# A change to a kernel

A Trainium2 kernel in Tile. Each change is traced through the code before it is run; then its result is given, and at the end why.

## The inputs

From the reference program:

~~~python
D_MODEL = 1024
BATCH = 1
SEQ = 1024
DEPTH = 1
DEC_BATCH = 8
DEC_SEQ = 1
PAST_LEN = 512
PAGE_SIZE = 128
D_MIX = D_MODEL
HEAD_DIM = 64
D_NSA = D_MIX // 2
N_HEADS = D_NSA // HEAD_DIM
N_KV = 2
GROUP = N_HEADS // N_KV
D_KV = 2 * N_KV * HEAD_DIM
CMP_BLOCK = 64
N_SELECT = 16
WINDOW = 512
Q_BLOCK = 64
D_POOL = D_MIX // 4
POOL_WINDOWS = (2, 4, 8, 16)
N_POOL_GROUPS = 4
POOL_GROUP_DIM = D_POOL // N_POOL_GROUPS
POOL_MAX = 16
D_GMLP = D_MIX - D_NSA - D_POOL
N_GMLP_GROUPS = 4
GMLP_GROUP_DIM = D_GMLP // N_GMLP_GROUPS
CHUNK = 128
D_IN = 2 * D_NSA + 3 * D_KV + 3 * N_HEADS + 2 * D_POOL + 3 * D_GMLP
EPS = 1e-6
NEG_INF = -1e30
SEL_FORCED = 1e4
SEL_INVALID = -1e4
kernel_name = 'hymba_nsa_pool_gmlp_step'
_first_inputs = setup_inputs
_narrow_inputs = setup_inputs
~~~

The reference program's inputs, by name, type and shape:

~~~text
x_prompt: float32 [1, 1024, 1024]
x_sample: float32 [8, 1, 1024]
cache_kv_cmp: float32 [1, 40, 128, 2, 2, 64]
cache_kv_sel: float32 [1, 40, 128, 2, 2, 64]
cache_kv_win: float32 [1, 8, 512, 2, 2, 64]
state_pool: float32 [1, 8, 15, 256]
page_table: int32 [8, 4]
norm_pre: float32 [1, 1024]
w_in: float32 [1, 1024, 3096]
cmp_pe: float32 [1, 2, 64, 64]
cmp_w1: float32 [1, 2, 64, 64]
cmp_w2: float32 [1, 2, 64, 64]
pool_w: float32 [1, 4, 64, 64]
pool_scale: float32 [1, 256]
gmlp_norm: float32 [1, 256]
gmlp_ws: float32 [1, 4, 128, 128]
gmlp_bs: float32 [1, 4, 128]
w_out: float32 [1, 1024, 1024]
norm_post: float32 [1, 1024]
~~~

## The kernel

This version passes the check below. Parts that the changes do not touch are left out, as marked.

~~~python
from contextlib import ExitStack
from inspect import isgeneratorfunction
import numpy as np
import concourse.bass as bass
import concourse.tile as tile
from concourse import mybir
from concourse._compat import with_exitstack
F32 = mybir.dt.float32
F16 = mybir.dt.float16
I32 = mybir.dt.int32
AF = mybir.ActivationFunctionType
ALU = mybir.AluOpType
AX = mybir.AxisListType
NT = 1032
CH = 344
NEG = -1e30
EPS = 1e-6
SLOTS = [(k, g) for g in range(4) for k in range(2)]
(G_KSK, G_KWK, G_KSV, G_KWV, G_Q, G_KCK, G_KCV, G_ZC0, G_U0, G_ZC1, G_U1,
 G_PIN0, G_ZB0, G_PIN1, G_ZB1, G_V0, G_ZA) = (0, 1, 2, 3, 4, 8, 9, 10, 11, 12, 13, 14, 15, 16, 17, 18, 19)
CP = {}
CT = {}
CE = {}
CD = {}
def _lay(table, items):
    o = 0
    for name, n in items:
        table[name] = (o, n)
        o += n
    return o
NCT = _lay(CT, [("ts", 1024), ("tw", 640)])
NCP = _lay(CP, [("tc", 128), ("mc", 128), ("sl", 8), ("bm", 8),
                ("cnt", 32), ("qsc", 4)])
# ... lines 34 to 40 stand in the diff
    nc = tc.nc
    V, S, G, Y = nc.vector, nc.scalar, nc.gpsimd, nc.sync
    PS = bass.MemoryType.PSUM
    fp = ctx.enter_context(tc.tile_pool(name="fp", bufs=2, space=PS))
    sp = ctx.enter_context(tc.tile_pool(name="sp", bufs=2, space=PS))
    op = ctx.enter_context(tc.tile_pool(name="op", bufs=2, space=PS))
    C = tc.alloc_tile_pool(name="C", bufs=1, side="left")
    W = tc.alloc_tile_pool(name="W", bufs=1, side="left")
    X = tc.alloc_tile_pool(name="X", bufs=1, side="left")
    RW = tc.alloc_tile_pool(name="RW", bufs=1, side="right")
    D = tc.alloc_tile_pool(name="D", bufs=1, side="right")
    ctx.enter_context(tc.manual_schedule())
    def mm(out, l, r, st, en):
        nc.tensor.matmul(out, lhsT=l, rhs=r, start=st, stop=en)
    bg = []
    posts = []
    hold = {}
    def bg_step():
        for g in list(bg):
            try:
                next(g)
            except StopIteration:
                bg.remove(g)
    def run_post(p):
        r = p() if p is not None else None
        if r is not None:
            bg.append(r)
            if not isgeneratorfunction(p):
                return
            try:
                next(r)
            except StopIteration:
                bg.remove(r)
    def flush():
        while posts:
            run_post(posts.pop(0))
    def need(*keys):
        n = 0
        while any(k not in hold for k in keys):
            flush()
            bg_step()
            n += 1
            assert n < 60, keys
    live = [0]
    now = [0.0]
    pool = [0.0]
    def later(us):
        pool[0] = max(pool[0], now[0]) + us
        return pool[0]
    def until(t):
        while now[0] < t:
            yield
    def busy(n=1):
        return "attn" in hold and live[0] + n > 5
    def grab(n=1):
        live[0] += n
    def wait(*keys):
        while any(k not in hold for k in keys):
            yield 0, None
    def settle():
        n = 0
        flush()
        while bg:
            bg_step()
            flush()
            n += 1
            assert n < 60
    def chunk(gen):
        r = next(gen, None)
        if r is None:
            return None
        flush()
        if r[1] is not None:
            posts.append(r[1])
        now[0] += r[0]
        return r[0]
    def drain(gen):
        while chunk(gen) is not None:
            pass
    cpt = C.tile([128, NCP], F32, name="cpt")
# ... lines 121 to 172 left out
        return W.tile(shape or [128, NT], dt, tag="t32", name=name, bufs=5)
# ... lines 174 to 191 left out
    def split_w(gi):
        raw = raws.pop(gi)
# ... lines 194 to 220 left out
    def sq_x(k):
        x = xraw.pop(k)
# ... lines 223 to 248 left out
    def nxt_load():
        if dloads:
            kind, b = dloads.pop(0)
# ... lines 252 to 318 left out
    p2 = op.tile([128, 512], F32, tag="o", name="p2")
    pq = op.tile([128, 512], F32, tag="o", name="pq")
    for k in range(4):
        t_mms(p2[:, :CH], ws2, 0, k, k == 0, False)
# ... lines 323 to 336 left out
    for k in range(4, 8):
        t_mms(p2[:, :CH], ws2, 0, k, False, k == 7)
# ... lines 339 to 380 left out
    order = [G_KSV, G_KWV, G_V0, "vg", G_Q, G_Q + 1, G_Q + 2, G_Q + 3, G_KCK, G_KCV,
             G_ZA, G_ZA + 1, G_ZA + 2, G_ZA + 3,
             G_ZC0, G_U0, G_ZC1, G_U1, G_PIN1, G_ZB1, G_PIN0, G_ZB0]
# ... lines 384 to 390 left out
    def tgroup(gi, scale, post, pre=None):
        while busy(2):
            yield 0, None
        grab()
        prefetch(gi)
        ws = wsp[gi]
        t = t32(f"t{gi}")
        for c in range(3):
            if c == 0 and pre is not None:
                evac(t, pre, c, scale)
                continue
            ps = fp.tile([128, 512], F32, tag="f", name=f"ps{gi}_{c}")[:, :CH]
            for k in range(8):
                t_mms(ps, ws, c, k, k == 0, k == 7)
            def done(c=c, ps=ps):
                evac(t, ps, c, scale)
                if c == 2:
                    return post(t)
            yield 3.5, done
# ... lines 410 to 430 left out
    def prep(kind, b):
        x = draw.pop((kind, b))
# ... lines 433 to 436 left out
    def dec_cmp():
# ... lines 438 to 441 left out
        for b in range(8):
# ... lines 443 to 446 left out
            hl = chl.pop(("c", b))
# ... lines 448 to 499 left out
    def cmp_attn(bt):
        yield from wait("kvc", "invg")
        while busy(3):
            yield 0, None
        grab(2)
        ps = fp.tile([128, 512], F32, tag="f", name=f"sc{bt}")
        for t4 in range(4):
            i = bt * 4 + t4
            for s in range(8):
                o = ps[:, t4 * 128 + s * 16:t4 * 128 + s * 16 + 16]
                mm(o, qa[:, i, s], kca[:, 0, s % 2], True, False)
                mm(o, qa[:, i, s], kca[:, 1, s % 2], False, True)
        def done():
            B4 = [128, 4, 8, 16]
            t = t32(f"ct{bt}", B4)
            tab = ccp("tc").rearrange("p (i n) -> p i n", n=16)[:, bt * 4:bt * 4 + 4]
            mk = ccp("mc").rearrange("p (i n) -> p i n", n=16)[:, bt * 4:bt * 4 + 4]
            tf = t.rearrange("p i s n -> p (i s) n")
            m = W.tile([128, 32], F32, tag="cm", name=f"cm{bt}", bufs=1)
            m3 = m.rearrange("p (i s) -> p i s", s=8)
            mb = m.unsqueeze(2).to_broadcast([128, 32, 16])
            V.tensor_tensor(t, ps.rearrange("p (i s n) -> p i s n", s=8, n=16),
                            tab.unsqueeze(2).to_broadcast(B4), ALU.add)
            yield
            V.tensor_reduce(m, tf, AX.X, ALU.max)
            V.tensor_tensor(tf, tf, mb, ALU.subtract)
            tq = t.rearrange("p i s n -> p i (s n)")
            V.tensor_tensor(t, t, ccp("sl").unsqueeze(1).unsqueeze(3).to_broadcast(B4), ALU.mult)
            S.activation(tq, tq, AF.Exp)
            yield
            V.tensor_tensor(t, t, mk.unsqueeze(2).to_broadcast(B4), ALU.mult)
            V.tensor_reduce(m, tf, AX.X, ALU.add)
            V.tensor_scalar(m, m, 1e-30, None, ALU.max)
            V.tensor_tensor(m3, m3, invg[:, bt * 4:bt * 4 + 4, :, 0], ALU.mult)
            V.reciprocal(m, m)
            V.tensor_tensor(tf, tf, mb, ALU.mult)
            hl = t32(f"chl{bt}", [128, 2, 512], F16)
            tt = t.rearrange("p i s n -> p (i s n)")
            S.activation(hl[:, 0], tt, AF.Copy)
            yield
            V.tensor_tensor(hl[:, 1], tt, hl[:, 0], ALU.subtract)
            Y.dma_start_transpose(out=pct[:, bt * 8:bt * 8 + 8], in_=hl.rearrange("p h c -> p (h c)"))
            hold[f"pct{bt}"] = 1
            grab(-2)
        yield 1.7, done
# ... lines 545 to 584 left out
    def dec_k():
        st = sp.tile([128, 2, 8, 4, 16], F32, tag="s", name="st")
        for b in range(8):
# ... lines 588 to 591 left out
            hl = chl.pop(("k", b))
# ... lines 593 to 607 left out
    def dec_soft():
# ... lines 609 to 638 left out
        s2 = sp.tile([128, 1024], F32, tag="s", name="s2")
        for br in range(2):
            o = s2[br * 64:br * 64 + 64, 512:520]
# ... lines 642 to 644 left out
        for j in range(4):
            nc.tensor.transpose(s2[:, j * 128:j * 128 + 128], sts[:, j].rearrange("p b h -> p (b h)"), cce("ident"))
        def done_b():
            pd = D.tile([128, 640], F32, tag="th", name="pd", bufs=1)
            V.tensor_tensor_reduce(pd[:, 0:520], s2[:, 0:520], cce("td"), cce("nsl"), 3e38, ALU.add, ALU.min,
# ... lines 650 to 684 left out
    def dec_v():
# ... lines 686 to 688 left out
        for b in range(8):
            if b < 7:
                prep("v", b + 1)
            hl = chl.pop(("v", b))
            if b == 0:
# ... lines 694 to 697 left out
                p2 = pcd[:, 0]
                mm(od[:, 0], vcd[:, 0], p2, False, False)
                mm(od[:, 0], vcd[0:64, 1], p2[0:64], False, False)
# ... lines 701 to 780 left out
    def vnorm():
        big = yza_t.pop("v")
# ... lines 783 to 805 left out
    def zagroup(c):
# ... lines 807 to 825 left out
        yield from half(1)
# ... lines 827 to 830 left out
            V.scalar_tensor_tensor(zt[:, 0], ps[:, 0:8], 1.0 / 64, R[:, 1024:NT], ALU.mult, ALU.mult)
            S.activation(zt[:, 1], zt[:, 0], AF.Tanh, scale=0.5)
            yield
            V.scalar_tensor_tensor(yzd[:, c], zt[:, 1], 1.0, zt[:, 0], ALU.add, ALU.mult)
            hold[f"zd{c}"] = 1
        yield 0.65, done_d
        yield from half(0)
    def dec_mix():
        need("zd0", "zd1", "zd2", "zd3")
        t = yzd
        for k in range(2):
            a = k * 64
            V.tensor_tensor(t[a:a + 64], oda[a:a + 64].rearrange("p (b k g) -> p k g b", k=2, g=4)[:, k],
                            yzd[a:a + 64], ALU.mult)
        V.tensor_scalar(t, t, 2.0 ** -11, None, ALU.mult)
        hilo(md[:, 0], md[:, 1], t)
        yield 0, None
    def post_silu(nm):
        def f(t):
            while busy():
                yield
            grab()
            y = t32(f"y{nm}")
            S.activation(y, t, AF.Tanh, scale=0.5)
            yield
            if nm[1] == "b":
                V.scalar_tensor_tensor(y, y, 1.0, t, ALU.add, ALU.mult)
            else:
                G.tensor_scalar(y, y, 1.0, None, ALU.add)
                G.tensor_tensor(y, y, t, ALU.mult)
                yield from until(later(4.0))
            grab(-1)
            yield
            hold[nm] = y
        return f
    def post_u(f2):
        def f(t):
            while f"zc{f2}" not in hold:
                yield
            G.tensor_tensor(t, t, hold.pop(f"zc{f2}"), ALU.mult)
            grab(-1)
            yield from until(later(2.3))
            hold[f"w{f2}"] = t
        return f
    def gmlp(f2):
        yield from wait("vn", f"w{f2}")
        while busy():
            yield 0, None
        grab()
        yc = t32(f"yc{f2}")
        def fin():
            V.tensor_scalar(yc[:, 1024:NT], vnd[:, f2], ccd("ws0")[:, f2:f2 + 1], ccd("bs0")[:, f2:f2 + 1],
                            ALU.mult, ALU.add)
            G.tensor_tensor(yc, yc, hold.pop(f"w{f2}"), ALU.mult)
            grab(-1)
            yield from until(later(2.3))
            yield
            S.activation(mxg[:, f2, 0], yc, AF.Copy)
            G.tensor_tensor(mxg[:, f2, 1], yc, mxg[:, f2, 0], ALU.subtract)
            grab(-1)
            yield from until(later(3.3))
            hold[f"mxg{f2}"] = 1
        for h in range(2):
            ps = fp.tile([128, 4, 128], F32, tag="f", name=f"gp{f2}{h}")
            for n4 in range(4):
                n = h * 4 + n4
                for g2 in range(2):
                    g = f2 * 2 + g2
                    o = ps[g2 * 64:g2 * 64 + 64, n4]
                    l0, l1 = vnh[:, 0, n, g * 64:g * 64 + 64], vnh[:, 1, n, g * 64:g * 64 + 64]
                    w0, w1 = wst[:, 0, g * 128:g * 128 + 128], wst[:, 1, g * 128:g * 128 + 128]
                    mm(o, l0, w0, True, False)
                    mm(o, l1, w0, False, False)
                    mm(o, l0, w1, False, True)
            def done(h=h, ps=ps):
                y4 = yc[:, h * 512:h * 512 + 512].rearrange("p (n i) -> p n i", i=128)
                V.scalar_tensor_tensor(y4, ps, 1.0 / 64, bst[:, f2].unsqueeze(1).to_broadcast([128, 4, 128]),
                                       ALU.mult, ALU.add)
                if h == 1:
                    return fin()
            yield 1.4, done
    def post_pin(f2):
        def f(t):
            while "mxg0" not in hold or "mxg1" not in hold:
                yield
            if "mx" not in hold:
                hold["mx"] = C.tile([128, 2, 2, NT], F16, tag="mxp", name="mxp")
            hl = hold["mx"][:, f2]
            dsh = W.tile([128, 8, 16], F32, tag="dsh", name=f"dsh{f2}", bufs=1)
            Y.dma_start(dsh[:, :, 0:15], A["stT"][f2])
            G.dma_start(A["o_pp"][f2], t[:, 1009:1024])
            for h in range(2):
                while busy():
                    yield
                grab()
                ab = t32(f"ab{f2}{h}", [128, 2, 528])
                a, b = ab[:, 0], ab[:, 1]
                if h == 0:
                    G.memset(ab[:, :, 0:16], 0.0)
                    G.tensor_copy(a[:, 16:17], t[:, 0:1])
                    G.tensor_tensor(a[:, 17:528], t[:, 1:512], t[:, 0:511], ALU.add)
                else:
                    G.tensor_tensor(a[:, 2:528], t[:, 498:1024], t[:, 497:1023], ALU.add)
                if f2 == 0:
                    G.tensor_tensor(b[64:128, 16:528], a[64:128, 16:528], a[64:128, 14:526], ALU.add)
                else:
                    l4, l8 = (16, 16) if h == 0 else (4, 8)
                    G.tensor_tensor(b[:, l4:528], a[:, l4:528], a[:, l4 - 2:526], ALU.add)
                    G.tensor_tensor(a[:, l8:528], b[:, l8:528], b[:, l8 - 4:524], ALU.add)
                    G.tensor_tensor(b[64:128, 16:528], a[64:128, 16:528], a[64:128, 8:520], ALU.add)
                yield from until(later(4.8 if f2 else 2.4))
                df = a[:, 16:528]
                c = slice(h * 512, h * 512 + 512)
                for k in range(2):
                    r = slice(k * 64, k * 64 + 64)
                    w = (2, 4, 8, 16)[f2 * 2 + k]
                    src = (a, b)[k]
                    n0 = 0
                    if h == 0:
                        n0 = 16
                        V.tensor_tensor(df[r, 0:16], src[r, 16:32], ccp("cnt")[r, f2 * 16:f2 * 16 + 16], ALU.mult)
                        V.tensor_tensor(df[r, 0:16], df[r, 0:16], t[r, 0:16], ALU.subtract)
                    V.scalar_tensor_tensor(df[r, n0:], src[r, 16 + n0:528], 1.0 / w, t[r, h * 512 + n0:h * 512 + 512],
                                           ALU.mult, ALU.subtract)
                S.activation(hl[:, 0, c], df, AF.Copy)
                if h == 1:
                    dd = W.tile([128, 2, 8], F32, tag="sd", name=f"sd{f2}", bufs=1)
                    V.tensor_copy(dsh[:, :, 15], t[:, 1024:NT])
                    G.dma_start(A["o_ps"][f2], dsh[:, :, 1:16])
                    for k in range(2):
                        r = slice(k * 64, k * 64 + 64)
                        w = (2, 4, 8, 16)[f2 * 2 + k]
                        V.tensor_reduce(dd[r, 0], dsh[r, :, 16 - w:16], AX.X, ALU.add)
                        V.scalar_tensor_tensor(dd[r, 1], dd[r, 0], 1.0 / w, t[r, 1024:NT], ALU.mult, ALU.subtract)
                    S.activation(hl[:, 0, 1024:NT], dd[:, 1], AF.Copy)
                yield
                G.tensor_tensor(hl[:, 1, c], df, hl[:, 0, c], ALU.subtract)
                tend = later(1.2)
                grab(-1)
            V.tensor_tensor(hl[:, 1, 1024:NT], dd[:, 1], hl[:, 0, 1024:NT], ALU.subtract)
            grab(-1)
            yield from until(tend)
            hold[f"dh{f2}"] = 1
        return f
    def poolmm(f2):
        yield from wait(f"dh{f2}", f"zb{f2}")
        mxp = hold["mx"]
        hl = mxp[:, f2]
        y = hold.pop(f"zb{f2}")
        w = wpl[:, :, f2 * 128:f2 * 128 + 128]
        def fin():
            S.activation(mxp[:, f2, 0], y, AF.Copy)
            G.tensor_tensor(mxp[:, f2, 1], y, mxp[:, f2, 0], ALU.subtract)
            grab(-1)
            yield from until(later(3.3))
            hold[f"mxp{f2}"] = 1
        for c in range(3):
            ps = fp.tile([128, 512], F32, tag="f", name=f"pp{f2}{c}")[:, :CH]
            c0 = c * CH
            mm(ps, w[:, 0], hl[:, 0, c0:c0 + CH], True, False)
            mm(ps, w[:, 0], hl[:, 1, c0:c0 + CH], False, False)
            mm(ps, w[:, 1], hl[:, 0, c0:c0 + CH], False, True)
            def done(c=c, c0=c0, ps=ps):
                V.scalar_tensor_tensor(y[:, c0:c0 + CH], ps, psc2[:, f2:f2 + 1], y[:, c0:c0 + CH],
                                       ALU.mult, ALU.mult)
                if c == 2:
                    return fin()
            yield 0.45, done
    qs = ccp("qsc")
    def weave(main, side, per):
        owed = 0.0
        while True:
            c = chunk(main)
            if c is None:
                return
            bg_step()
            owed += c
            while side and owed >= per:
                owed -= per
                if chunk(side[0]) is None:
                    side.pop(0)
                    continue
                bg_step()
    def group_q(g):
        return tgroup(G_Q + g, qs[:, g:g + 1], lambda t: post_q(g, t))
    side = [dec_cmp()]
    weave(tgroup(G_KSV, 1.0 / 64, lambda t: post_v(0, t), pre=p2[:, :CH]), side, PARAM["p0"])
    weave(tgroup(G_KWV, 1.0 / 64, lambda t: post_v(1, t)), side, PARAM["p0"])
    weave(vgroup(), side, PARAM["p0"])
    side.append(dec_gates())
    for g in range(4):
        weave(group_q(g), side, PARAM["p1"])
    flush()
    dec_q()
    side += [dec_k(), dec_soft()]
    weave(tgroup(G_KCK, 1.0 / 64, lambda t: post_kc(0, t)), side, PARAM["p2"])
    weave(tgroup(G_KCV, 1.0 / 64, lambda t: post_kc(1, t)), side, PARAM["p2"])
    side += [prompt_cmp(), dec_v()]
    Y.dma_start(ctt, A["ct"])
    for c in range(4):
        weave(zagroup(c), side, PARAM["p3"])
    while side:
        drain(side.pop(0))
    settle()
    D.release()
    AT = tc.alloc_tile_pool(name="AT", bufs=1, side="right", reuse_waits="tile")
    outp = {}
    live[0] = 0
    hold["attn"] = 1
    def spans(i):
        n = min(i + 1, 5)
        return (0, i + 1, 0), (1, n, i + 1)
    def qk(u):
        i, s0, nh = u
        nt = i + 1 + min(i + 1, 5)
        P = AT.tile([128, nh, nt * 128], F32, tag="P", name=f"P{i}_{s0}", bufs=2)
        sm = AT.tile([128, nh, 4], F32, tag="sm", name=f"sm{i}_{s0}", bufs=4)
        for h in range(nh):
            s = s0 + h
            k = s % 2
            r = slice(k * 64, k * 64 + 64)
            slope = 2.0 ** -(SLOTS[s][0] * 4 + SLOTS[s][1] + 1)
            ps = None
            banks = []
            for br, n, o in spans(i):
                T = n * 128
                if ps is None or n > 4 or i > 3:
# ... lines 1058 to 1066 left out
                banks.append((ps, z))
            for (br, n, o), (ps, z) in zip(spans(i), banks):
# ... lines 1069 to 1080 left out
        H = AT.tile([128, 2, nh, nt * 128], F16, tag="H", name=f"H{i}_{s0}", bufs=2)
# ... lines 1082 to 1098 left out
    def pv(u, pt):
        i, s0, nh = u
        nt = i + 1 + min(i + 1, 5)
        if s0 % 4 == 0:
            obank[i, s0 // 4] = op.tile([128, 512], F32, tag="o", name=f"O{i}_{s0 // 4}")
# ... lines 1104 to 1124 left out
    def combine(i, h):
        ob = obank.pop((i, h)).rearrange("p (s h d) -> p s h d", h=2, d=64)
# ... lines 1127 to 1143 left out
    def open_out():
        X.release()
        outp["O"] = tc.alloc_tile_pool(name="O", bufs=1, side="left", reuse_waits="tile")
        outp["gpb"] = outp["O"].tile([128, 1024], F32, name="gpb")
        bg.append(split_wo())
        yield 0.1, None
    def early_wo():
        load_wo(0)
        yield 0.1, None
# ... lines 1153 to 1155 left out
    def load_wo(q, pool=None):
        f = forder[q]
        if pool is None:
# ... lines 1159 to 1163 left out
        wot[f] = now[0] + 5.0
        G.dma_start(wor[f], A["wo"][f])
    def split_wo():
        todo = list(range(1, 8))
        def more():
            while todo and sum(free):
                if free[0]:
                    free[0] = 0
                    load_wo(todo.pop(0))
                elif busy():
                    return
                else:
                    free[1] -= 1
                    grab()
                    load_wo(todo.pop(0), W)
        free = [0, 2]
        more()
        for q, f in enumerate(forder):
            while f not in wor or now[0] < wot[f]:
                yield
                more()
            raw = wor.pop(f)
            w = outp["O"].tile([128, 2, 1024], F16, name=f"wo{f}")
            S.activation(w[:, 0], raw, AF.Copy, scale=64.0)
            V.scalar_tensor_tensor(w[:, 1], raw, 64.0, w[:, 0], ALU.mult, ALU.subtract)
            if f in wow:
                grab(-1)
                free[1] += 1
            else:
                free[0] = 1
            more()
            if q == 1:
                Y.dma_start(outp["gpb"], A["gpb"])
            outp[f] = w
            if q % 2:
                yield
                for x in forder[q - 1:q + 1]:
                    wo[x] = outp[x]
    def mixl(f, hl, i):
        if f < 4:
            return hold[f"ma{i}"][:, hl * 4 + f]
        t = hold["mx"] if f < 6 else mxg
        return t[:, (f - 4) % 2, hl, i * 128:i * 128 + 128]
    def outproj(i):
        O = outp["O"]
        xr = O.tile([128, 1024], F32, tag="xr", name=f"xr{i}", bufs=1)
        Y.dma_start(xr, A["xn"][i * 128:(i + 1) * 128])
        sq = O.tile([128, 4], F32, tag="sq", name=f"sq{i}", bufs=2)
        rows = {}
        while busy():
            yield 0, None
        grab()
        def fin():
            o32 = rows[0]
            G.tensor_tensor(sq[:, 2:3], sq[:, 0:1], sq[:, 1:2], ALU.add)
            G.tensor_scalar(sq[:, 2:3], sq[:, 2:3], 1.0 / 1024, 4096 * EPS, ALU.mult, ALU.add)
            G.tensor_tensor(sq[:, 3:4], sq[:, 2:3], nhalf[:, 0:1], ALU.pow)
            yield
            V.scalar_tensor_tensor(o32, o32, sq[:, 3:4], xr, ALU.mult, ALU.add)
            Y.dma_start(A["o_y"][i * 128:(i + 1) * 128], o32)
            grab(-1)
        for n in range(2):
            ps = fp.tile([128, 512], F32, tag="f", name=f"op{i}{n}")
            c = slice(n * 512, n * 512 + 512)
            for q, f in enumerate(forder):
                while f not in wo:
                    yield 0, None
                yield from wait(("mxg0", "mxg1", "mxp1", "mxp0")[q] if q < 4 else f"ma{i}")
                mm(ps, mixl(f, 0, i), wo[f][:, 0, c], q == 0, False)
                mm(ps, mixl(f, 0, i), wo[f][:, 1, c], False, False)
                mm(ps, mixl(f, 1, i), wo[f][:, 0, c], False, q == 7)
                if q < 7 and (q == 3 or len(wo) < 8):
                    yield (0.65 if len(wo) < 8 else 2.6), None
            def done(n=n, c=c, ps=ps):
                if n == 0:
                    rows[0] = t32(f"o32{i}", [128, 1024])
                o32 = rows[0]
                S.activation(o32[:, c], ps, AF.Square, accum_out=sq[:, n:n + 1])
                V.tensor_tensor(o32[:, c], ps, outp["gpb"][:, c], ALU.mult)
                if n == 1:
# ... lines 1244 to 1251 stand in the diff
        for dt in range(8):
            o = ps[:, dt * 8:dt * 8 + 8]
            for f in range(8):
                if f < 4:
                    r = md[:, 0, f], md[:, 1, f]
                else:
                    t = hold["mx"] if f < 6 else mxg
                    r = t[:, (f - 4) % 2, 0, 1024:NT], t[:, (f - 4) % 2, 1, 1024:NT]
                w = wo[f][:, :, dt * 128:dt * 128 + 128]
                mm(o, w[:, 0], r[0], f == 0, False)
                mm(o, w[:, 0], r[1], False, False)
                mm(o, w[:, 1], r[0], False, f == 7)
            if dt == 3:
                yield 2.6, None
        o32 = O.tile([128, 8, 8], F32, name="do32")
        both = W.tile([128, 2, 64], F32, tag="dsh", name="dsq", bufs=1)
        sq = both[:, 0]
        xsd = both[:, 1].rearrange("p (a b) -> p a b", a=8)
        Y.dma_start(xsd, A["xTs"])
        def done():
            S.activation(sq, ps[:, 0:64], AF.Square)
            V.tensor_copy(o32.rearrange("p a b -> p (a b)"), ps[:, 0:64])
            hold["dsq"] = 1
        yield 2.6, done
        yield from wait("dsq")
        ps2 = fp.tile([128, 512], F32, tag="f", name="dops2")
        mm(ps2[:, 0:64], one1, sq, True, True)
        def fin():
            r = O.tile([128, 8], F32, name="dor")
            V.tensor_reduce(r, ps2[:, 0:64].rearrange("p (d b) -> p b d", b=8), AX.X, ALU.add)
            V.tensor_scalar(r, r, 1.0 / 1024, 4096 * EPS, ALU.mult, ALU.add)
            G.tensor_tensor(r, r, nhalf[:, 0:8], ALU.pow)
            yield
            V.tensor_tensor(o32, o32, r.unsqueeze(1).to_broadcast([128, 8, 8]), ALU.mult)
            V.tensor_tensor(o32, o32, ccd("gpost").unsqueeze(2).to_broadcast([128, 8, 8]), ALU.mult)
            V.tensor_tensor(o32, o32, xsd, ALU.add)
            Y.dma_start(A["o_yd"], o32)
        yield 0.2, fin
    units = []
    for i in range(7, -1, -1):
# ... lines 1292 to 1325 stand in the diff
    G.dma_start(A["o_kww"], A["cwin"])
    for st in range(n + 3):
        t0 = now[0]
        flush()
        u = units[st - 1] if 1 <= st <= n else None
        if u is not None:
            P, sm = pend[u]
            H = norm_a(u, P, sm)
        if st < n:
            pend[units[st]] = qk(units[st])
        if u is not None:
# ... lines 1337 to 1348 stand in the diff
            pv(v, pend.pop(v))
            e = v[1] + v[2]
            if e % 4 == 0:
# ... lines 1352 to 1361 stand in the diff
def _consts():
    f = np.float32
    p = np.arange(128)[:, None]
    cp = np.zeros((128, NCP), f)
    ce = np.zeros((128, NCE), f)
    ct = np.zeros((128, NCT), f)
    def put(t, lay, name, v):
        o, n = lay[name]
        t[:, o:o + n] = np.asarray(v, f).reshape(-1, n) if np.ndim(v) else v
    j = np.arange(1024)[None, :]
    d = p - (j - 896)
    put(ct, CT, "ts", np.where(d >= 0, -d.astype(f), f(NEG)))
    j = np.arange(640)[None, :]
    d = p - j + 512
    put(ct, CT, "tw", np.where((d >= 0) & (d < 512), -d.astype(f), f(NEG)))
    i = np.arange(8)[None, :, None]
    n = np.arange(16)[None, None, :]
    d = 128 * i + p[:, :, None] - (64 * (n + 1) - 1)
    put(cp, CP, "tc", np.where(d >= 0, -d.astype(f), f(NEG)).reshape(128, 128))
    put(cp, CP, "mc", (d >= 0).reshape(128, 128))
    heads = np.array([k * 4 + g for k, g in SLOTS])
    sl = 2.0 ** -(heads + 1.0)
    put(cp, CP, "sl", np.broadcast_to(sl[None], (128, 8)))
    put(cp, CP, "bm", (p // 16) == np.arange(8)[None])
    t = np.arange(16)[None]
    cnt = np.zeros((128, 2, 16))
    for f2 in range(2):
        w = np.where(p < 64, (2, 8)[f2], (4, 16)[f2])
        cnt[:, f2] = 1.0 / np.minimum(w, t + 1)
    put(cp, CP, "cnt", cnt.reshape(128, 32))
    g = np.arange(4)[None]
    put(cp, CP, "qsc", 2.0 ** ((p // 64) * 4 + g + 1) / 512.0)
    put(ce, CE, "ident", np.eye(128))
    put(ce, CE, "bones", (p // 64) == (np.arange(128)[None] // 64))
    put(ce, CE, "tril", p <= np.arange(128)[None])
    b = (p // 8) % 8
    h = p % 8
    put(ce, CE, "oneh", b == np.arange(8)[None])
    s = np.arange(512)[None]
    d = 512 - s + 0 * p
    ok = (p < 64) | (d < 512)
    td = np.concatenate([np.where(ok, -d.astype(f), f(NEG)),
                         np.where(b == np.arange(8)[None], f(0), f(NEG))], axis=1)
    put(ce, CE, "td", td)
    c = np.arange(64)[None]
    put(ce, CE, "tcd", np.where(b == c // 8, -(512.0 - (64 * (c % 8 + 1) - 1)), NEG))
    gs = np.zeros((128, 8, 3))
    for x in range(128):
        gs[x, SLOTS.index((h[x, 0] // 4, h[x, 0] % 4))] = 1.0
    put(ce, CE, "gsel", gs.reshape(128, 24))
    put(ce, CE, "nsl", -(2.0 ** -(h + 1.0)))
    return cp, ce, ct
_SPEC = {
    "o_y": (1024, 1024), "o_yd": (128, 8, 8), "o_kc": (2, 128, NT), "o_ks": (2, 128, NT), "o_kw": (2, 128, NT),
    "o_kww": (8, 511, 256), "o_pp": (2, 128, 15), "o_ps": (2, 128, 8, 15), "o_gv": (128, 256),
    "o_gvs": (128, 2, 8),
}
def _layout(inp):
    a = {k: np.asarray(v) for k, v in inp.items()}
    c = np.ascontiguousarray
    x = a["x_prompt"][0]
    xs = a["x_sample"][:, 0]
    r = {}
    xT = np.concatenate([x.T, xs.T], axis=1)
    r["xT"] = c(xT.reshape(8, 128, NT))
    r["xTs"] = c(xs.T.reshape(8, 128, 8).transpose(1, 0, 2))
    r["xn"] = c(x)
    r["xs"] = c(xs)
    w = a["w_in"][0]
    cols = np.cumsum([0, 512, 256, 256, 256, 24, 512, 256, 256, 256, 256, 256])
    q, kc, ks, kw, gl, za, pin, zb, u, v, zc = [w[:, cols[i]:cols[i + 1]] for i in range(11)]
    perm = lambda m: m.reshape(-1, 2, 4, 64).transpose(0, 2, 1, 3).reshape(-1, 512)
    q, za = perm(q), perm(za)
    gl = gl.reshape(-1, 2, 4, 3).transpose(0, 2, 1, 3).reshape(-1, 24)
    wt = [ks[:, :128], kw[:, :128], ks[:, 128:], kw[:, 128:]]
    wt += [q[:, i * 128:i * 128 + 128] for i in range(4)]
    wt += [kc[:, :128], kc[:, 128:], zc[:, :128], u[:, :128], zc[:, 128:], u[:, 128:],
           pin[:, :128], zb[:, :128], pin[:, 128:], zb[:, 128:], v[:, :128]]
    wt += [za[:, i * 128:i * 128 + 128] for i in range(4)]
    kt = lambda m: m.reshape(8, 128, -1).transpose(1, 0, 2)
# ... lines 1442 to 1483 left out
def kernel(**inputs):
    import concourse.bacc as bacc
    from concourse.bass_utils import run_bass_kernel_spmd
# ... lines 1487 to 1509 left out
~~~

## The check

Each version is built for the chip and then run in the instruction-level simulator with its race detector on. The run must end, and the outputs must be finite and agree with the reference within bounds. A version can fail by a data race, a semaphore race, a deadlock, NaN or inf, wrong values, a read of memory that it has not written, or a refusal by the build. The simulator fills memory that was never written with NaN and refuses most reads of bytes that still belong to an earlier tile. Tile gives a tile its slot at its first write; tiles of one tag take their slots in the order in which the code first writes them, while other ready work may be reordered; a deadlock over slots is found when the kernel is built.

## Change 1, to the kernel above

~~~diff
--- before.py
+++ after.py
@@ -34,7 +34,7 @@
 NCE = _lay(CE, [("ident", 128), ("bones", 128), ("tril", 128), ("oneh", 8), ("td", 520), ("tcd", 64),
                 ("gsel", 24), ("nsl", 1)])
 NCD = _lay(CD, [("gpre", 8), ("gpost", 8), ("psc", 2), ("gn", 2), ("ws0", 2), ("bs0", 2)])
-PARAM = {"step": 4.8, "p0": 4.0, "p1": 4.0, "p2": 1.8, "p3": 2.5}
+PARAM = {"s1": 6.0, "s2": 5.4, "banks": 2, "p0": 4.0, "p1": 4.0, "p2": 1.8, "p3": 2.5}
 NCX = 128 + 256 + 256
 @with_exitstack
 def tile_hymba(ctx: ExitStack, tc: tile.TileContext, A: dict):
@@ -1244,8 +1244,8 @@
                     return fin()
             yield 2.6, done
     def dec_out():
+        yield from wait("mxp0", "mxp1", "mxg0", "mxg1")
         O = outp["O"]
-        yield from wait("mxp0", "mxp1", "mxg0", "mxg1")
         while len(wo) < 8:
             yield 0, None
         ps = fp.tile([128, 512], F32, tag="f", name="dops")
@@ -1292,34 +1292,36 @@
         nh = (4, 2, 2, 1, 1, 1, 1, 1)[i]
         units += [(i, s, nh) for s in range(0, 8, nh)]
     fill = []
+    side = []
     def take(budget):
-        while budget > 0 and fill:
+        banks = 0
+        c = 0
+        while side and c == 0:
+            c = chunk(side[0])
+            if c is None:
+                side.pop(0)
+                c = 0
+            elif c == 0:
+                break
+        if c:
+            budget -= c
+            banks = 1
+        while budget > 0 and fill and banks < PARAM["banks"]:
             c = chunk(fill[0])
             if c is None:
                 fill.pop(0)
                 continue
             if c == 0:
                 break
+            banks += len(posts) > 0
             budget -= c
         return min(budget, 0.0)
-    def mixed(a, b, *keys):
-        yield from wait(*keys)
-        for x in a:
-            yield x
-            y = next(b, None)
-            if y is not None and y[0]:
-                yield y
-        yield from b
-    fill += [cmp_attn(1), dec_mix(),
-             mixed(tgroup(G_ZC0, 1.0 / 64, post_silu("zc0")), cmp_attn(0)),
-             tgroup(G_U0, 1.0 / 128, post_u(0)),
-             mixed(tgroup(G_ZC1, 1.0 / 64, post_silu("zc1")), gmlp(0)),
-             mixed(tgroup(G_U1, 1.0 / 128, post_u(1)), iter(()), "mxg0"),
-             mixed(tgroup(G_PIN1, 1.0 / 64, post_pin(1)), gmlp(1)),
-             mixed(tgroup(G_ZB1, 1.0 / 64, post_silu("zb1")), iter(()), "mxg1"),
-             mixed(tgroup(G_PIN0, 1.0 / 64, post_pin(0)), poolmm(1)), early_wo(),
-             mixed(tgroup(G_ZB0, 1.0 / 64, post_silu("zb0")), iter(()), "mxp1"),
-             open_out(), poolmm(0)]
+    fill += [tgroup(G_ZC0, 1.0 / 64, post_silu("zc0")), tgroup(G_U0, 1.0 / 128, post_u(0)),
+             tgroup(G_ZC1, 1.0 / 64, post_silu("zc1")), tgroup(G_U1, 1.0 / 128, post_u(1)),
+             tgroup(G_PIN1, 1.0 / 64, post_pin(1)), tgroup(G_ZB1, 1.0 / 64, post_silu("zb1")),
+             tgroup(G_PIN0, 1.0 / 64, post_pin(0)), early_wo(), tgroup(G_ZB0, 1.0 / 64, post_silu("zb0")),
+             open_out()]
+    side += [cmp_attn(1), dec_mix(), cmp_attn(0), gmlp(0), gmlp(1), poolmm(1), poolmm(0), dec_out()]
     pend = {}
     n = len(units)
     owed = 0.0
@@ -1337,12 +1339,12 @@
             pend[u] = norm_b(u, P, sm, H)
         bg_step()
         if st >= n:
-            take(PARAM["step"])
+            take(PARAM["s2" if "O" in outp else "s1"])
         else:
             i, s0, nh = units[st]
             size = nh * (i + 1 + min(i + 1, 5))
             now[0] += 0.19 * size
-            owed = take(owed + PARAM["step"] - 0.19 * size)
+            owed = take(owed + PARAM["s2" if "O" in outp else "s1"] - 0.19 * size)
             now[0] = max(now[0], t0 + 0.33 * size + 0.8)
         if st >= 3:
             v = units[st - 3]
@@ -1352,10 +1354,10 @@
                 run_post(lambda: combine(v[0], v[1] // 4))
             if e == 8:
                 fill.append(outproj(v[0]))
-    fill.insert(1, dec_out())
-    while fill:
+    while fill or side:
         take(1.0)
         bg_step()
+        now[0] += 1.0
     settle()
     for p in (AT, RW, outp["O"], W, C):
         p.release()
~~~

### Trace

**Step 1. The diff in order.**
- `PARAM`: "step" becomes "s1" 6.0, "s2" 5.4 and "banks" 2. No memory is touched.
- `dec_out`: `O = outp["O"]` moves behind the wait on the four mix keys.
- `take`: a new list `side` is tried first for one chunk, then `fill` up to two banks. This touches the issue order of tags "f" and "t32".
- `mixed` is removed, and with it the explicit waits "mxg0" before U1, "mxg1" before ZB1 and "mxp1" before ZB0.
- `fill` holds projection groups; `side` holds `cmp_attn(1), dec_mix, cmp_attn(0), gmlp(0), gmlp(1), poolmm(1), poolmm(0), dec_out`.
- The main loop picks s1 or s2. The tail loops on `fill or side` and adds 1.0 to `now`.

**Step 2. `dec_out` and `outp["O"]`.** Could "mxp0" be held before `open_out` runs? `poolmm(0)` needs "zb0", set by a post of the ZB0 group, and then three chunks in three separate takes. `open_out` directly follows ZB0 in `fill`, and a positive budget reaches it in a take or two. `O = outp["O"]` then finds its key. Every reader of "step" has been replaced, so no old key is left.

**Step 3. Can `cmp_attn(0)` starve?** It needs `live` at most 2, and `side` is sequential, so starvation would stop `gmlp`. Sizes for i=7 are 13, so each step adds 2.47 to `now`, has a floor of 5.09, and earns 3.53 of budget.
- st 0: `cmp_attn(1)` issues, live 2; ZC0 c0, live 3; owed -1.67; now 7.67 (counting from 0).
- st 1: `dec_mix` yields 0; ZC0 c1; now 13.64.
- st 2: `cmp_attn(0)` sees live 3 and yields 0; ZC0 c2; now 19.61.
- st 3: `cmp_attn(1)`'s `done` ends, live 1; `post_silu` grabs, live 2; `cmp_attn(0)` tests 2+3>5, false, and is admitted, live 4.

The starvation suspicion closes at `while busy(3):` in st 3.

**Step 4. Middle trips.**
- st 3 ends at now 24.7 and st 4 at 29.8, U0 being refused at live 4. st 5: zc0's `t` is freed, U0 c0 and c1, now 39.27. st 6: U0 c2, 45.24. st 7: `post_u(0)`, ZC1 c0, 51.21.
- st 8 (size 12, +3.72): "w0" held, `gmlp(0)` first chunk, now 55.97. st 9: second chunk and ZC1 c1, 63.15. st 10: ZC1 c2, 68.93.
- st 11 to 13: U1's three chunks; "mxg0" is held at st 13; now 86.27.
- st 14, 15: PIN1 c0, c1; now 97.83. `post_u(1)` multiplies at st 15.
- st 16 (size 11, +3.91): "w1" held, `gmlp(1)` first chunk, PIN1 c2; 104.82.
- st 17: PIN1's last post puts `post_pin(1)` on `bg`. It spins on `while "mxg0" not in hold or "mxg1" not in hold`. `gmlp(1)` second chunk and ZB1 c0; 111.81.
- st 18, 19: ZB1 c1, c2; now 122.99.

The removed waits no longer hold ZB1 and PIN0 back until "mxg1".

**Step 5. Do two `post_pin` generators overlap?** Each writes a tile of `tag="dsh"`, `bufs=1`, at its start by `Y.dma_start(dsh[:, :, 0:15], ...)`. Its last uses of `dsh` lie only in the h == 1 half: `V.tensor_copy(dsh[:, :, 15], ...)`, `G.dma_start(A["o_ps"][f2], dsh[:, :, 1:16])`, `V.tensor_reduce(dd[r, 0], dsh[...])`.
- st 20: `fin` of `gmlp(1)` writes mxg and sets its time to 126.29; `post_silu` for zb1 starts; PIN0 tests live 3+2>5, false, and issues c0; now 128.58.
- st 21: `post_pin(1)` is earlier in `bg` than `fin`, so it still spins; `fin` then holds "mxg1". PIN0 c1; now 134.17.
- st 22: `post_pin(1)` passes its wait, allocates `mxp`, writes dsh1, takes `ab10` (live 4), issues h == 0 GpSimd work, and yields until 134.17+4.8 = 138.97. PIN0 c2; now 139.76.
- st 23: `flush` runs PIN0's last `done`, which returns `post_pin(0)`, appended to `bg`. `bg_step` first lets `post_pin(1)` finish h == 0's vector work and reach its `yield`. It then starts `post_pin(0)`: both mxg keys are held, so it issues `Y.dma_start(dsh0)` at once.

At that point none of dsh1's h == 1 uses has been issued; they need another `ab` and another `until(later(4.8))`. So dsh0's first write stands in the program before dsh1's vector copy, its outgoing DMA and its reductions, with one slot for both.

**Step 6. Does some guard order them?** `busy()` counts only t32 slots; live is about 4 with room for a grab, and `dsh` is written before the grab anyway. "mxg0" and "mxg1" are satisfied for both generators alike. Nothing in `post_pin(0)` waits for "dh1" or "mxp1". A shift by one step does not remove the overlap: PIN0's post is ready at st 23, while `post_pin(1)` needs at least two further steps to reach its last `dsh` use. No line closes this.

**Step 7. Consequence.** dsh0's first write cannot get the slot until dsh1 is released after its last reader. That write sits on Y. The schedule is manual, so the issued order is kept. Behind it in the same queue stand later Y transfers.

The lines of `norm_b` and `pv` are left out, so which queue carries attention's transposes is not visible. `cmp_attn` uses `Y.dma_start_transpose`, and attention's probabilities need the same turn before the value matmuls.

If Y is held, those value matmuls stall the PE. The Trainium skill's PSUM page says matmuls start and complete in program order, so the later score matmuls stall, and VectorE, a strict FIFO by the same page, stalls on their evacuation. The copy `V.tensor_copy(dsh[:, :, 15], t...)` for dsh1 stands behind that work and is what the slot waits for. The circle closes, and Tile would find it over slots during the build.

**Step 8. Remaining places.** `tag="sd"` with bufs=1 has a shorter life: dd1 is written in h == 1 of f2=1 and read after one `yield`; dd0 comes later. `dsq` in `dec_out` shares "dsh" but waits for "mxp0", behind both users. For `poolmm`, keys "dh" and "zb" precede each read, `mxp` being written per `f2`. The tail loop now moves `now`, so `until` can end there. `X.release()` against late side readers cannot be settled, since the tiles' pools are left out.

**Step 9. Weighing.** The one fault followed to an end is the overlap of two `dsh` tiles in a single slot. It lies on a path that hand arithmetic reaches with several steps of margin. The forecast is a slot deadlock at build.

Verdict before the run: it deadlocks (chance of passing: 9 in 100).

### Result

The version deadlocked.

~~~text
DeadlockException: Deadlock detected!
Tile dsh0_5699 (needed by I-5700, InstDMACopy from kernel.py::920) is waiting for a slot of tag 'dsh' of pool 'W' (bufs=1); all of that tag's slots are held by dsh1_5600.
Tile H4_1_5846 (needed by I-5847, InstActivation from kernel.py::1085) is waiting for a slot of tag 'H' of pool 'AT' (bufs=2); all of that tag's slots are held by H4_0_5795, H5_7_5734.
If the tiles on a line above must be live at the same time, raise bufs= for their tag or give some of them another tag.
  line 1496, in kernel: with tile.TileContext(nc) as tc:
~~~

## Trying a fix

Step 5 found it: `dsh0_5699`, written by the copy I-5700, waits for the one slot held by `dsh1_5600`. `H4_1_5846` behind `H4_0_5795` and `H5_7_5734` is the attention stall. This repair keeps `post_pin(0)` off `dsh` until "dh1".

~~~diff
--- before.py
+++ after.py
@@ -912,5 +912,5 @@
     def post_pin(f2):
         def f(t):
-            while "mxg0" not in hold or "mxg1" not in hold:
+            while "mxg0" not in hold or "mxg1" not in hold or (f2 == 0 and "dh1" not in hold):
                 yield
             if "mx" not in hold:
~~~

"dh1" is set only after every use of `dsh1` and `dd1` is issued, so both single slots pass on in program order without more SBUF. PIN0 keeps its `t32` slot longer, which could starve a grab; `post_pin(1)` already holds its `ab` and passes from one half to the next without a gap. The larger risk is a fault hidden behind this one, such as the interleaving of `dec_out` with `outproj` in "f" or the early `X.release()`. Chance of passing: 74 in 100.

The patched version deadlocked.

~~~text
DeadlockException: Deadlock detected!
Tile xr2_7813 (needed by I-7814, InstDMACopy from kernel.py::1210) is waiting for a slot of tag 'xr' of pool 'O' (bufs=1); all of that tag's slots are held by xr3_7731.
Tile mh0_7875 (needed by I-7876, InstActivation from kernel.py::1136) is waiting for a slot of tag 'mh' of pool 'AT' (bufs=1); all of that tag's slots are held by mh1_7673.
If the tiles on a line above must be live at the same time, raise bufs= for their tag or give some of them another tag.
  line 1496, in kernel: with tile.TileContext(nc) as tc:
~~~

### A second try, on top of the first

The `dsh` fault is gone; another shows that it hid. `xr2_7813`, needed by the copy I-7814, waits for `xr3_7731`; `mh0_7875`, needed by I-7876, waits for `mh1_7673`. The new `take` counts no bank for `outproj(3)`'s end, so it enters `outproj(2)` at once. There `Y.dma_start(xr, ...)` is issued before `chunk` flushes the last `done` of `outproj(3)`, whose `fin` reads `xr3` only one `bg_step` later. Y stands at I-7814. Likely, from the left-out lines of `combine`, a transpose of `mh1` stands behind it, `mh0` waits for that, and `fin` queues behind `mh0`. This repair issues that read before the next `xr` load. A key set in `fin` does so however `take` divides its budget; a second `xr` slot needs space not printed.

~~~diff
--- before.py
+++ after.py
@@ -1206,4 +1206,6 @@
         return t[:, (f - 4) % 2, hl, i * 128:i * 128 + 128]
     def outproj(i):
+        if i < 7:
+            yield from wait(f"xr{i + 1}")
         O = outp["O"]
         xr = O.tile([128, 1024], F32, tag="xr", name=f"xr{i}", bufs=1)
@@ -1221,4 +1223,5 @@
             yield
             V.scalar_tensor_tensor(o32, o32, sq[:, 3:4], xr, ALU.mult, ALU.add)
+            hold[f"xr{i}"] = 1
             Y.dma_start(A["o_y"][i * 128:(i + 1) * 128], o32)
             grab(-1)
~~~

The units run from i=7 down, so `outproj(i)` always follows `outproj(i + 1)`, and its load now follows the last read of the old `xr`. The wait stands before the grab and yields 0, so `take` breaks and the next `bg_step` ends `fin`; nothing that `fin` needs waits for this load. The risks left are a shifted interleaving with `combine` or `dec_out`, a slot cycle over "mh" of its own, and a race that the simulator has not yet reached. Chance of passing: 77 in 100.

The patched version passed the check.

The pass confirms both orders together; it tests neither hunk alone, was not on a chip, and leaves the path through `combine` a guess. The patch cures the fault, but holds back matmuls that need no `xr`; by the code, loading `xr` in `fin`, beside its read, would serve too, but that was not run. "one `bg_step` later" and "the next `bg_step` ends `fin`" are false: two are needed. "counts no bank" holds for exhaustion; the last chunk counts one. "until "dh1"" is stricter than `dsh` needs.

## Why change 1 failed

A `bufs=1` slot passes on only if every use of the old tile can finish without anything queued behind the new tile's first write. In `post_pin` that first write comes before several yields and the last reads after them. In the kernel that passed first, `mixed` made ZB1 wait for "mxg1", so the six chunks of ZB1 and PIN0 gave `post_pin(1)` a head start; that is pacing, not a lock.

The same rule decides the second fault. `outproj` loads `xr` when it starts and reads it in `fin`. `done` only returns `fin()`, which `run_post` appends without starting: the first `bg_step` reaches its `yield`, the second issues the read. Meanwhile `take` can enter the next `outproj` in the same call, and so can the tail, which calls no `flush` of its own. No lock stood here before the change either. The first run does not show whether change 1 alone already had this fault or the first patch's pacing brought it, so "another shows that it hid" says more than the runs do.

On a chip. The build stops while the instructions are being ordered, so no program exists and nothing reaches a chip.

The trace in hindsight. Steps 5 and 6 decided the first failure, and both hold: `dsh0` is issued at st 23, and the ids agree, since they put it before `H5_7`, which belongs to st 24.

Step 7 rested on left-out lines: its path through the PE and VectorE is a guess. The message shows another blocked place, the activation writing `H4_1`, and settles that the build finds the cycle.

Step 8 looked at "dsh", "sd" and `mxp`, but not at "xr", another `bufs=1` tag written early and read after a yield; the second run failed there. Its doubt about `X.release()` was not settled by the failures; the check found no fault there in the patched version.

To carry over. When a change removes waits that paced generators or alters how chunks are issued, check each tag with few slots, here `bufs=1`, that a generator writes early and uses after later yields or in a post. If a new instance can need the old tile's slot before the old tile's last use is issued, that use must need nothing queued behind the new first write; otherwise the write must be issued after it, or, as the message says, `bufs=` raised or another tag given.
